# A change to a kernel

A Trainium2 kernel in raw Bass. Each change is traced through the code before it is run; then its result is given, and at the end why.

## The inputs

From the reference program:

~~~python
D_MODEL = 1024
BATCH = 1
SEQ = 512
DEPTH = 1
HEAD_DIM = 64
N_ATTN_HEADS = 8
ATTN_WIDTH = N_ATTN_HEADS * HEAD_DIM
N_CONV_GROUPS = 8
CONV_WIDTH = D_MODEL - ATTN_WIDTH
CONV_K = 3
IN_WIDTH = 3 * ATTN_WIDTH + 3 * CONV_WIDTH
DILATED_BRANCHES = ((128, 1), (512, 4), (2048, 16))
MAX_HALF = max(w // 2 for w, _ in DILATED_BRANCHES)
Q_BLOCK = 128
N_EXPERTS = 32
TOP_K = 4
D_FF = D_MODEL
SWIGLU_ALPHA = 1.702
SWIGLU_LIMIT = 7.0
EXPERT_BLOCK = 256
RMS_EPS = 1e-5
NEG_INF = -1e30
kernel_name = "hybrid_dilated_attn_shortconv_moe_encoder"
_drawn_inputs = setup_inputs
def setup_inputs(seed: int = 0) -> dict:
    key = jax.random.key(seed)
    ks = jax.random.split(key, 16)
    f32 = jnp.float32
    def gain(k, n):
        return jnp.ones((DEPTH, n), f32) + 0.02 * jax.random.normal(k, (DEPTH, n), f32)
    return {
        "x": jax.random.normal(ks[0], (BATCH, SEQ, D_MODEL), f32),
        "mix_norm_g": gain(ks[1], D_MODEL),
        "w_in": jax.random.normal(ks[2], (DEPTH, D_MODEL, IN_WIDTH), f32) * D_MODEL ** -0.5,
        "conv_w": jax.random.normal(ks[3], (DEPTH, CONV_K, CONV_WIDTH), f32) * CONV_K ** -0.5,
        "attn_out_norm_g": gain(ks[4], ATTN_WIDTH),
        "conv_out_norm_g": gain(ks[5], CONV_WIDTH),
        "w_out": jax.random.normal(ks[6], (DEPTH, D_MODEL, D_MODEL), f32) * D_MODEL ** -0.5,
        "ffn_norm_g": gain(ks[7], D_MODEL),
        "w_router": jax.random.normal(ks[8], (DEPTH, D_MODEL, N_EXPERTS), f32) * D_MODEL ** -0.5,
        "b_router": 0.01 * jax.random.normal(ks[9], (DEPTH, N_EXPERTS), f32),
        "w_gate_up": jax.random.normal(ks[10], (DEPTH, N_EXPERTS, D_MODEL, 2 * D_FF), f32) * D_MODEL ** -0.5,
        "b_gate_up": 0.01 * jax.random.normal(ks[11], (DEPTH, N_EXPERTS, 2 * D_FF), f32),
        "w_down": jax.random.normal(ks[12], (DEPTH, N_EXPERTS, D_FF, D_MODEL), f32) * D_FF ** -0.5,
        "b_down": 0.01 * jax.random.normal(ks[13], (DEPTH, N_EXPERTS, D_MODEL), f32),
        "final_norm_g": jnp.ones((D_MODEL,), f32) + 0.02 * jax.random.normal(ks[14], (D_MODEL,), f32),
    }
def setup_inputs(seed=0):
    import zlib
    import numpy as np
    out = dict(_drawn_inputs(seed))
    spreads = {}
    factors = {'b_gate_up': 8.0, 'b_down': 8.0, 'final_norm_g': 2.873}
    for name, (base, spread) in spreads.items():
        noise = np.random.default_rng([zlib.crc32(name.encode()), seed]).standard_normal(out[name].shape)
        drawn = base * np.exp(spread * noise) if base else spread * noise
        out[name] = __import__('jax').numpy.asarray(drawn.astype(out[name].dtype))
    for name, factor in factors.items():
        out[name] = (out[name] * factor).astype(out[name].dtype)
    return out
~~~

## The kernel

This version passes the check below. Parts that the changes do not touch are left out, as marked.

~~~python
from contextlib import ExitStack
import math
import concourse.bass as bass
from concourse import mybir
P = 128
F32 = mybir.dt.float32
F32R = mybir.dt.float32r
I32 = mybir.dt.int32
U32 = mybir.dt.uint32
ALU = mybir.AluOpType
ACT = mybir.ActivationFunctionType
AX = mybir.AxisListType
SEQ, D_MODEL = 512, 1024
TT = SEQ // P
KD = D_MODEL // P
HEADS, HEAD_DIM = 8, 64
AW = HEADS * HEAD_DIM
CW = D_MODEL - AW
NA, NC_ = AW // P, CW // P
BRANCHES = ((128, 1), (512, 4), (2048, 16))
# ... lines 21 to 35 left out
GROUP = 32
GROUPS = TILE // GROUP
QUARTER = D_MODEL // 4
COLS = P // GROUP
ROUNDS = -(-SEQ // TILE)
# ... lines 41 to 54 left out
def build(nc, x, mix_norm_g, w_in, conv_w, attn_out_norm_g, conv_out_norm_g, w_out, ffn_norm_g,
# ... lines 56 to 61 left out
    xn_rows = nc.dram_tensor("xn_rows", (SEQ, D_MODEL), F32, kind="Internal").ap()
    lists = nc.dram_tensor("lists", (ROWS, 4), U32, kind="Internal").ap()
    sum_rows = nc.dram_tensor("sum_rows", (SEQ, D_MODEL), F32, kind="Internal").ap()
# ... lines 65 to 67 left out
    def sem(name):
        return ctx.enter_context(nc.semaphore(name))
# ... lines 70 to 75 left out
    with ctx:
# ... lines 77 to 81 left out
        ident = sb("ident", [P, P])
# ... lines 83 to 87 left out
        ss_x, std_x, rstd_x = (stats[:, TT * i:TT * i + TT] for i in range(3))
# ... lines 89 to 92 left out
        max_s = sb("max_s", [P, HEADS * TT])
        neg_max = sb("neg_max", [P, HEADS * TT])
        den = sb("den", [P, HEADS * TT])
        rden = sb("rden", [P, HEADS * TT])
# ... lines 97 to 103 left out
        K, W = 1024, 896
        merged = overlay(0, ("merged", [P, KD, SEQ], F32))
        sq_x = overlay(0, ("sq_x", [P, D_MODEL], F32))
        xnT_hi, xnT_lo = overlay(16 * K, ("xnT_hi", [P, KD, SEQ], F32R), ("xnT_lo", [P, KD, SEQ], F32R))
        qk_hi, qk_lo = overlay(48 * K, ("qk_hi", [P, 2, 2, SEQ], F32R), ("qk_lo", [P, 2, 2, SEQ], F32R))
        v_sb = overlay(64 * K, ("v_sb", [P, TT, AW], F32))
        x_sb = overlay(64 * K, ("x_sb", [P, TT, D_MODEL], F32))
        probs, pT = overlay(80 * K, ("probs", [P, TT, SEQ], F32), ("pT", [P, 2, TT, SEQ], F32))
        diff, step4, step16, seen, seen_b, seen_c = overlay(
            80 * K, ("diff", [P, W], I32), ("step4", [P, W], I32), ("step16", [P, W], I32),
            ("seen", [P, W], F32), ("seen_b", [P, W], F32), ("seen_c", [P, W], F32))
        absd, log_m, bias_h, gb_sb, gc_sb, u_sb, z_sb, sq_sb, tap = overlay(
            104 * K, ("absd", [P, W], F32), ("log_m", [P, W], F32), ("bias_h", [P, 2, W], F32),
            ("gb_sb", [P, SEQ], F32), ("gc_sb", [P, SEQ], F32), ("u_sb", [P, 2, SEQ], F32),
            ("z_sb", [P, SEQ + 2], F32), ("sq_sb", [P, 2, SEQ], F32), ("tap", [P, SEQ], F32))
        mT_hi, mT_lo = overlay(16 * K, ("mT_hi", [P, KD, SEQ], F32R), ("mT_lo", [P, KD, SEQ], F32R))
        x1 = overlay(48 * K, ("x1", [P, TT, D_MODEL], F32))
        x1T = overlay(64 * K, ("x1T", [P, KD, SEQ], F32))
# ... lines 122 to 138 left out
                                ("x_got", [P, D_MODEL], F32))
        gate_in, lin_in, sig_in = overlay(
            48 * K, ("gate_in", [P, GROUPS, QUARTER], F32), ("lin_in", [P, GROUPS, QUARTER], F32),
            ("sig_in", [P, GROUPS, QUARTER], F32))
        y_out, raw_c, raw_d = overlay(64 * K, ("y_out", [P, D_MODEL], F32), ("raw_c", [P, 2, CHUNK], F32),
                                      ("raw_d", [P, 1, CHUNK], F32))
        b_dn, b_row, b_gu, raw_a, raw_e = overlay(98 * K, ("b_dn", [P, 2 * D_FF], F32), ("b_row", [P, 2, QUARTER], F32),
                                     ("b_gu", [P, 2, QUARTER], F32), ("raw_a", [P, 2, CHUNK], F32),
                                     ("raw_e", [P, 1, CHUNK], F32))
        g_fin_row = overlay(92 * K, ("g_fin_row", [P, D_MODEL], F32))
        with ExitStack() as expert_banks:
            gu_bank = expert_banks.enter_context(nc.psum_tensor("gu_bank", [P, GROUPS, 512], F32))
        bank = [ctx.enter_context(nc.psum_tensor(f"bank{i}", [P, 512], F32)) for i in range(8)]
        x_loaded = [sem(f"x_loaded{t}") for t in range(TT)]
        x_again = sem("x_again")
        params_loaded = sem("params_loaded")
        g_mix_loaded = sem("g_mix_loaded")
# ... lines 156 to 161 stand in the diff
        xT_turned, xnT_hi_ready, xnT_lo_ready = sem("xT_turned"), sem("xnT_hi_ready"), sem("xnT_lo_ready")
        front_hi, front_lo, mix_half_used = sem("front_hi"), sem("front_lo"), sem("mix_half_used")
        first_loaded = [sem("first_loaded0"), sem("first_loaded1")]
        first_hi, first_lo = sem("first_hi"), sem("first_lo")
        sums_taken = sem("sums_taken")
        proj_ready, proj_hi_ready, proj_taken = sem("proj_ready"), sem("proj_hi_ready"), sem("proj_taken")
        scores_ready, scores_taken = sem("scores_ready"), sem("scores_taken")
        max_ready, exp_ready, probs_ready = sem("max_ready"), sem("exp_ready"), sem("probs_ready")
        probs_turned, pT_act_ready, pT_dve_ready = sem("probs_turned"), sem("pT_act_ready"), sem("pT_dve_ready")
        pair_ready, pair_taken = sem("pair_ready"), sem("pair_taken")
        sq_attn_ready, sq_attn_summed = sem("sq_attn_ready"), sem("sq_attn_summed")
        conv_ready = sem("conv_ready")
        sq_conv_ready, sq_conv_summed = sem("sq_conv_ready"), sem("sq_conv_summed")
        var_g_ready, std_g_ready = sem("var_g_ready"), sem("std_g_ready")
        mT_hi_ready, mT_lo_ready = sem("mT_hi_ready"), sem("mT_lo_ready")
        mix_ready, mix_taken = sem("mix_ready"), sem("mix_taken")
        x1_turned, x1T_act_ready, x1T_dve_ready = sem("x1_turned"), sem("x1T_act_ready"), sem("x1T_dve_ready")
# ... lines 179 to 218 left out
        def later(first, b, step):
            return first if isinstance(b, int) and b == 0 else b * step + first
        assert BODY * JOB == TURNS * RAW
# ... lines 222 to 255 left out
        def _(sp):
            for t in range(TT):
                sp.dma_start(x_sb[:, t, :], x[0, t * P:(t + 1) * P, :]).then_inc(x_loaded[t], 16)
# ... lines 259 to 281 left out
            def wait_slot(m, b, turns):
# ... lines 283 to 290 left out
                elif m == RAW_FRONT:
# ... lines 292 to 294 left out
                    sp.wait_ge(scores_taken, HEADS * TT)
# ... lines 296 to 321 left out
            sp.wait_ge(extra_ready, 1)
            sp.wait_ge(lists_ready, 16 * TT * TOPK)
            sp.dma_start(g_fin_row[:, :], final_norm_g.partition_broadcast(P)).then_inc(g_fin_loaded, 16)
            stored, used = (fixed(sp, later(FIRST * n, count, BODY * n)) for n in (16, JOB))
            sp.wait_ge(y_stored, stored)
            sp.wait_ge(w_used, used)
            for t in range(TT):
                sp.dma_start(raw01[:, t, 0:D_MODEL], sum_rows[t * P:(t + 1) * P, :]).then_inc(sum_loaded[t], 16)
            for t in range(TT):
                sp.wait_ge(out_ready, t + 1)
                sp.dma_start(out[0, t * P:(t + 1) * P, :], raw01[:, t, 0:D_MODEL]).then_inc(out_stored, 16)
            sp.wait_ge(out_stored, 16 * TT)
        @block.gpsimd
        def _(pool):
            steps = 0
            def made(ins):
                nonlocal steps
                steps += 1
# ... lines 340 to 367 stand in the diff
                    pool.wait_ge(scores_taken, (h - 1) * TT)
# ... lines 369 to 375 stand in the diff
                     (conv_c[:, 0, :], conv_w[0, 0].rearrange("(k p) -> p k", p=P)),
                     (conv_c[:, 1, :], conv_w[0, 1].rearrange("(k p) -> p k", p=P)),
                     (conv_c[:, 2, :], conv_w[0, 2].rearrange("(k p) -> p k", p=P)),
                     (g_ffn_row[:, :], ffn_norm_g[0].partition_broadcast(P)),
                     (b_r[:, :], b_router[0].partition_broadcast(P)),
                     (w_r[:, :, :], w_router[0].rearrange("(k p) e -> p k e", p=P))]
            for dst, src in per_p:
                pool.dma_start(dst, src, allow_slow_non_contiguous=True).then_inc(params_loaded, 16)
            def convolve(c):
                dst = merged[:, NA + c, :]
                pool.wait_ge(proj_taken, conv_tile(CONV_DONE[c]) + 1)
                made(pool.tensor_tensor(z_sb[:, 1:SEQ + 1], gc_sb[:, :], u_sb[:, c % 2, :], ALU.mult))
                made(pool.tensor_scalar(dst, z_sb[:, 0:SEQ], conv_c[:, 0, c:c + 1], None, ALU.mult))
                for i in (1, 2):
                    made(pool.tensor_scalar(tap[:, :], z_sb[:, i:SEQ + i], conv_c[:, i, c:c + 1], None, ALU.mult))
                    made(pool.tensor_tensor(dst, dst, tap[:, :], ALU.add))
                pool.tensor_tensor(dst, dst, gb_sb[:, :], ALU.mult).then_inc(conv_ready, 1)
                pool.wait_ge(conv_ready, c + 1)
            pool.wait_ge(params_loaded, 16 * 9)
            for h in range(1, HEADS):
                bias(h)
# ... lines 397 to 400 left out
            pool.wait_ge(scores_ready, HEADS * TT)
# ... lines 402 to 405 left out
            made(pool.memset(empty[:, :], NONE))
            pool.dma_start(lists.rearrange("(p r) c -> p (r c)", p=P), empty[:, :]).then_inc(lists_emptied, 16)
            pool.iota(iota_e[:, :], pattern=[[1, E]], base=0, channel_multiplier=0,
                      allow_small_or_imprecise_dtypes=True).then_inc(consts_made, 1)
            pool.iota(base_e[:, :], pattern=[[LIST, E]], base=0, channel_multiplier=0,
                      allow_small_or_imprecise_dtypes=True).then_inc(consts_made, 1)
            pool.iota(token[:, :], pattern=[[P, TT]], base=-NONE, channel_multiplier=1,
                      allow_small_or_imprecise_dtypes=True).then_inc(consts_made, 1)
            made(pool.memset(before[:, :], 1.0))
            pool.affine_select(out=before[:, :], in_=before[:, :], compare_op=ALU.is_gt, fill=0.0, base=0,
                               pattern=[[1, P]], channel_multiplier=-1).then_inc(consts_made, 1)
            made(pool.memset(entry[:, :, :], 0))
            pool.iota(entry[:, :, 0].bitcast(I32), pattern=[[P, TT], [0, TOPK]], base=0, channel_multiplier=1)\
                .then_inc(entry_made, 1)
            wait_used(pool, N_FRONT - 1)
            pool.iota(iota_n[:, :], pattern=[[1, TILE]], base=0, channel_multiplier=0,
                      allow_small_or_imprecise_dtypes=True).then_inc(iota_n_made, 1)
            pool.memset(x_got[:, :], 0.0).then_inc(x_got_cleared, 1)
            for t in range(2, TT):
                pool.wait_ge(xn_scaled, t + 1)
                pool.tensor_tensor(xn[:, t, :], xn[:, t, :], g_ffn_row[:, :], ALU.mult).then_inc(xn_pool_ready, 1)
            last_token = pool.to_reg(SEQ - 1)
# ... lines 428 to 431 left out
            def gather(j):
                row, lists_, turned = list_row(j), fixed(pool, j * 16 - 16), fixed(pool, j * 2)
# ... lines 434 to 437 left out
                pool.wait_ge(got_turned, turned)
# ... lines 439 to 443 left out
            def scatter(j, after):
# ... lines 445 to 448 left out
                pool.indirect_dma_start(out=sum_rows, in_=y_out[0:TILE, :], in_offset=None,
                                        out_offset=bass.IndirectOffsetOnAxis(ap=scatter_list[0:TILE, 0:1], axis=0),
                                        bounds_check=last_token, oob_is_err=False,
                                        compute_op=ALU.add).then_inc(y_stored, 16)
# ... lines 453 to 483 left out
            job(1)
            count = bodies(pool)
            with pool.Fori(0, count) as b:
                for n in range(FIRST, FIRST + BODY):
                    job(n, b)
            end = fixed(pool, later(FIRST, count, BODY))
            dn_loads = fixed(pool, later(FIRST * 16, count, BODY * 16))
            row = scatter(end - 2, lambda: list_row(end - 1))
            pool.wait_ge(b_dn_loaded, dn_loads)
            load_scatter_list(end - 1, row)
            spread_dn()
            stored = scatter(end - 1, lambda: fixed(pool, end * 16))
            pool.wait_ge(y_stored, stored)
            pool.wait_ge(x_gathered, stored)
        @block.scalar
        def _(act):
            act.dma_start(g_mix[:, :], mix_norm_g[0].rearrange("(k p) -> p k", p=P),
# ... lines 501 to 514 stand in the diff
                    wait_used(act, s - SPLIT_FRONT)
                act.activation(hi01[:, s % SPLIT_FRONT, :], raw01[:, s % RAW_FRONT, :], ACT.Copy)\
                   .then_inc(front_hi, 1)
            def split_first(n):
                act.wait_ge(first_loaded[n], 16)
                act.activation(first_half(hi01, n), first_half(raw01, n), ACT.Copy)\
                   .then_inc(first_hi if n == 0 else front_hi, 1)
            split_first(0)
            act.wait_ge(g_mix_loaded, 16)
            for k in range(KD):
                act.wait_ge(xT_turned, k + 1)
                act.activation(xnT_hi[:, k, :], bank[k][:, :], ACT.Copy, scale=g_mix[:, k:k + 1])\
                   .then_inc(xnT_hi_ready, 1)
            split_first(1)
            split_front(1)
            def take(s, n):
                i, kind = first_tile[s] + n, chunks[s][0]
                if kind != "qk":
# ... lines 533 to 540 left out
            def take_pair(p):
# ... lines 542 to 546 left out
                act.activation(sq_sb[:, 0, :], merged[:, p, :], ACT.Square).then_inc(sq_attn_ready, 1)
            def square_conv(c):
# ... lines 549 to 551 left out
                act.activation(sq_sb[:, 1, :], merged[:, NA + c, :], ACT.Square).then_inc(sq_conv_ready, 1)
            for h in range(HEADS):
# ... lines 554 to 558 left out
                for t in range(TT):
                    act.activation(probs[:, t, :], probs[:, t, :], ACT.Exp, bias=neg_max[:, h * TT + t:h * TT + t + 1],
                                   scale=HEAD_DIM ** -0.5, accum_out=den[:, h * TT + t:h * TT + t + 1])\
# ... lines 562 to 574 left out
            def load_bias_gu(j):
# ... lines 576 to 580 left out
                act.dma_start(b_row[0:P:GROUP, :, :], row.rearrange("o (two q n) -> (o q) two n", two=2, q=COLS))\
# ... lines 582 to 602 left out
            act.activation(std_g, std_g, ACT.Sqrt).then_inc(std_g_ready, 1)
            act.wait_ge(probs_turned, HEADS * TT)
# ... lines 605 to 608 left out
            def square_x1(t):
# ... lines 610 to 613 left out
                act.activation(sq_x1[:, :], x1[:, t, :], ACT.Square, accum_out=ss_1[:, t:t + 1])\
# ... lines 615 to 629 left out
            act.activation(std_1, std_1, ACT.Sqrt).then_inc(std_1_ready, 1)
# ... lines 631 to 643 left out
            def turned(j, dst, bank_ready, ready):
# ... lines 645 to 658 left out
            turned(0, xT, got_turned, xT_ready)
            sigmoid(0)
            def job(n, b=0):
# ... lines 662 to 666 left out
                turned(j + 1, xT, got_turned, xT_ready)
                sigmoid(j)
            turned(1, xT, got_turned, xT_ready)
# ... lines 670 to 675 left out
            scale_y(end - 2)
            load_bias_dn(end - 1)
            scale_y(end - 1)
            act.activation(std_f[:, 0:1], ss_1[:, 0:1], ACT.Sqrt)
            for t in range(TT):
                act.wait_ge(sum_loaded[t], 16)
                if t:
                    act.wait_ge(ss_f_ready, t)
                act.activation(y_out[:, :], raw01[:, t, 0:D_MODEL], ACT.Square, accum_out=ss_f[:, t:t + 1])\
                   .then_inc(ss_f_ready, 1)
                act.wait_ge(var_f_ready, t + 1)
                act.activation(std_f[:, t:t + 1], std_f[:, t:t + 1], ACT.Sqrt).then_inc(std_f_ready, 1)
        @block.vector
        def _(dve):
            steps = 0
            def did(ins):
                nonlocal steps
# ... lines 693 to 706 stand in the diff
                   .then_inc(var_x_ready, 1)
                dve.wait_ge(std_x_ready, t + 1)
                dve.reciprocal(rstd_x[:, t:t + 1], std_x[:, t:t + 1]).then_inc(rstd_x_ready, 1)
                dve.wait_ge(rstd_x_ready, t + 1)
                dve.tensor_scalar(x_sb[:, t, :], x_sb[:, t, :], rstd_x[:, t:t + 1], None, ALU.mult)\
                   .then_inc(x_scaled, 1)
            def split_front(s):
                dve.wait_ge(front_hi, s + 1)
                dve.wait_ge(front_loaded[s % RAW_FRONT], front_loads(s))
                if s >= SPLIT_FRONT:
                    wait_used(dve, s - SPLIT_FRONT)
                dve.tensor_tensor(lo01[:, s % SPLIT_FRONT, :], raw01[:, s % RAW_FRONT, :],
                                  hi01[:, s % SPLIT_FRONT, :], ALU.subtract).then_inc(front_lo, 1)
            def split_first(n):
                dve.wait_ge(first_loaded[n], 16)
                dve.wait_ge(first_hi if n == 0 else front_hi, 1)
                dve.tensor_tensor(first_half(lo01, n), first_half(raw01, n), first_half(hi01, n), ALU.subtract)\
# ... lines 724 to 726 left out
            for k in range(KD):
                dve.wait_ge(xnT_hi_ready, k + 1)
                dve.scalar_tensor_tensor(xnT_lo[:, k, :], bank[k][:, :], g_mix[:, k:k + 1], xnT_hi[:, k, :],
                                         ALU.mult, ALU.subtract).then_inc(xnT_lo_ready, 1)
# ... lines 731 to 734 left out
                if kind == "conv":
                    c = sum(x[0] == "conv" for x in chunks[:s]) * 2 + n
                    name, ch = CONV_TILES[c]
                    dst = {"gb": gb_sb[:, :], "gc": gc_sb[:, :], "u": u_sb[:, ch % 2, :]}[name]
                    if ch and name != "u" or name == "u" and ch > 1:
                        dve.wait_ge(conv_ready, ch if name != "u" else ch - 1)
                    dve.wait_ge(proj_ready, i + 1)
                    dve.tensor_copy(dst, bank[i % 2][:, :]).then_inc(proj_taken, 1)
                    return
                if kind == "v":
                    dve.wait_ge(proj_ready, i + 1)
                    dve.tensor_copy(v_sb[:, n, (s - 1) * 2 * P:s * 2 * P], bank[i % 2][:, 0:2 * P]).then_inc(proj_taken, 1)
                    return
                dve.wait_ge(proj_hi_ready, splits_to(i))
                b = chunks[s][1] % 2
                dve.tensor_tensor(qk_lo[:, b, n, :], bank[i % 2][:, :], qk_hi[:, b, n, :], ALU.subtract)\
                   .then_inc(proj_taken, 1)
# ... lines 752 to 759 stand in the diff
                if h:
                    dve.wait_ge(probs_turned, h * TT)
                for t in range(TT):
                    dve.wait_ge(scores_ready, h * TT + t + 1)
                    shift = (TT - 1 - t) * P
                    dve.tensor_tensor_reduce(probs[:, t, :], bank[2 + t % 2][:, :], bias_h[:, h % 2, shift:shift + SEQ],
                                             1.0, -3.0e38, ALU.add, ALU.max, max_s[:, h * TT + t:h * TT + t + 1])\
                       .then_inc(scores_taken, 1)
                dve.wait_ge(scores_taken, (h + 1) * TT)
                cols = slice(h * TT, (h + 1) * TT)
                dve.tensor_scalar(neg_max[:, cols], max_s[:, cols], -HEAD_DIM ** -0.5, None, ALU.mult)\
                   .then_inc(max_ready, 1)
                if h:
                    take(s - 1, 1)
                split_front(s + 1)
                dve.wait_ge(exp_ready, (h + 1) * TT)
                did(dve.reciprocal(rden[:, cols], den[:, cols]))
                for t in range(TT):
                    dve.tensor_scalar(probs[:, t, :], probs[:, t, :], rden[:, h * TT + t:h * TT + t + 1], None,
                                      ALU.mult).then_inc(probs_ready, 1)
# ... lines 780 to 789 left out
            def split_merged(k):
                dve.wait_ge(mT_hi_ready, k + 1)
                dve.scalar_tensor_tensor(mT_lo[:, k, :], merged[:, k, :], g_merge[:, k:k + 1], mT_hi[:, k, :],
                                         ALU.mult, ALU.subtract).then_inc(mT_lo_ready, 1)
# ... lines 794 to 800 left out
            dve.tensor_reduce(ss_g, bank[7][:, 0:TT * KD].rearrange("p (t g k) -> p t g k", t=TT, g=2),
                                  AX.X, ALU.add).then_inc(sums_taken, 1)
            dve.wait_ge(sums_taken, 1)
            dve.tensor_scalar(std_g, ss_g, 1.0 / AW, EPS, ALU.mult, ALU.add).then_inc(var_g_ready, 1)
            dve.wait_ge(std_g_ready, 1)
            did(dve.reciprocal(rstd_g, std_g))
            split_front(N_IN + 2)
            dve.wait_ge(x_again, 16 * TT)
            for t in range(TT):
                for n in range(2):
                    dve.wait_ge(mix_ready, 2 * t + n + 1)
                    dst = x1[:, t, n * 512:(n + 1) * 512]
                    dve.scalar_tensor_tensor(dst, bank[2 * t + n][:, :], rstd_g[:, 2 * t:2 * t + 1], dst,
                                             ALU.mult, ALU.add).then_inc(mix_taken, 1)
            split_front(N_IN + 3)
            for k in range(KD):
                ins = dve.tensor_scalar(w_r[:, k, :], w_r[:, k, :], g_ffn[:, k:k + 1], None, ALU.mult)
            ins.then_inc(w_r_ready, 1)
            def add_conv(t):
                for n in range(2):
                    dve.wait_ge(mix_ready, 2 * TT + 2 * t + n + 1)
                    dve.wait_ge(mix_taken, 2 * TT)
                    dst = x1[:, t, n * 512:(n + 1) * 512]
                    dve.scalar_tensor_tensor(dst, bank[2 * t + n][:, :], rstd_g[:, 2 * t + 1:2 * t + 2], dst,
                                             ALU.mult, ALU.add).then_inc(mix_taken, 1)
            def take_x1T(t):
                dve.wait_ge(x1_turned, 2 * t + 2)
                dve.tensor_copy(x1T[:, TT:KD, t * P:(t + 1) * P],
                                bank[2 * t + 1][:, :].rearrange("p (k n) -> p k n", k=TT)).then_inc(x1T_dve_ready, 1)
            add_conv(0)
            add_conv(1)
            take_x1T(0)
            add_conv(2)
            take_x1T(1)
            add_conv(3)
            take_x1T(2)
            take_x1T(3)
            dve.wait_ge(ss_1_ready, TT)
            dve.tensor_scalar(std_1, ss_1, 1.0 / D_MODEL, EPS, ALU.mult, ALU.add).then_inc(var_1_ready, 1)
# ... lines 840 to 846 stand in the diff
                                             ALU.mult, ALU.add))
                did(dve.max(top_v[:, t, :], logits[:, t, :]))
                did(dve.max_index(top_i[:, t, :], top_v[:, t, :], logits[:, t, :]))
                did(dve.tensor_copy(top_f[:, t, :], top_i[:, t, 0:TOPK]))
                did(dve.tensor_tensor(chosen[:, t, :, :], iota_e[:, :].unsqueeze(1).to_broadcast([P, TOPK, E]),
                                      top_f[:, t, :].unsqueeze(2).to_broadcast([P, TOPK, E]), ALU.is_equal))
                dve.tensor_reduce(mask[:, t, :], chosen[:, t, :, :].rearrange("p k e -> p e k"), AX.X, ALU.add)\
                   .then_inc(mask_ready, 1)
            dve.tensor_tensor(gexp[:, :, :], top_v[:, :, 0:TOPK], top_v[:, :, 0:1].to_broadcast([P, TT, TOPK]),
                              ALU.subtract).then_inc(gate_shift_ready, 1)
            def gain_xn(t):
                dve.wait_ge(xn_scaled, t + 1)
                dve.tensor_tensor(xn[:, t, :], xn[:, t, :], g_ffn_row[:, :], ALU.mult).then_inc(xn_dve_ready, 1)
            gain_xn(0)
            dve.wait_ge(router_ready, TT)
            dve.wait_ge(rank_ready, 1)
            dve.wait_ge(mask_ready, TT)
            did(dve.tensor_tensor(rank[:, :, :], bank[1][:, 0:TT * E].rearrange("p (t e) -> p t e", t=TT),
                                  base_e[:, :].unsqueeze(1).to_broadcast([P, TT, E]), ALU.add))
            dve.wait_ge(iota_n_made, 1)
            for t in range(TT):
                dve.tensor_scalar(pick[:, t, :], iota_n[:, :], rank[:, t, 0:1], mask[:, t, 0:1],
                                  ALU.is_equal, ALU.mult).then_inc(pick_ready, 1)
            gain_xn(1)
            dve.tensor_tensor(token_1[:, :], token[:, :], mask[:, :, 1], ALU.mult).then_inc(pick_1_ready, 1)
            for t in range(TT):
                dve.tensor_scalar(pick_1[:, t, :], iota_n[:, :], float(LIST), rank[:, t, 1:2],
                                  ALU.add, ALU.is_equal).then_inc(pick_1_ready, 1)
            for t in range(TT):
                did(dve.tensor_tensor(chosen_p[:, t, :, :], chosen[:, t, :, :],
                                      rank[:, t, :].unsqueeze(1).to_broadcast([P, TOPK, E]), ALU.mult))
            dve.wait_ge(places_1_ready, 1)
            dve.tensor_scalar(gather_list[0:TILE, 0:1], bank[4][0:TILE, 0:1], float(NONE), None, ALU.add)\
               .then_inc(list_1_ready, 1)
            did(dve.tensor_reduce(dest_f[:, :], chosen_p[:, :, :, :].rearrange("p t k e -> p (t k) e"), AX.X, ALU.add))
            did(dve.tensor_copy(dest[:, :], dest_f[:, :]))
            dve.wait_ge(gate_exp_ready, 1)
            did(dve.tensor_reduce(gsum[:, 0, :], gexp[:, :, :], AX.X, ALU.add))
            did(dve.reciprocal(gsum[:, 1, :], gsum[:, 0, :]))
            dve.wait_ge(entry_made, 1)
            for t in range(TT):
                ins = dve.tensor_scalar(entry[:, t * TOPK:(t + 1) * TOPK, 1].bitcast(F32), gexp[:, t, :],
                                        gsum[:, 1, t:t + 1], None, ALU.mult)
            ins.then_inc(entry_ready, 1)
            dve.wait_ge(counts_ready, 1)
            did(dve.tensor_reduce(cnt_f[:, 0:1], bank[5][:, 0:E], AX.X, ALU.max))
            did(dve.tensor_scalar(cnt_f[:, 1:2], cnt_f[:, 0:1], float(TILE), None, ALU.is_gt))
            for r in range(2, ROUNDS):
                did(dve.scalar_tensor_tensor(cnt_f[:, 1:2], cnt_f[:, 0:1], float(r * TILE), cnt_f[:, 1:2],
                                             ALU.is_gt, ALU.add))
            dve.tensor_copy(extra_sb[:, :], cnt_f[:, 1:2]).then_inc(extra_ready, 1)
            def spread_gu():
                dve.stream_shuffle(b_gu[:, :, :], b_row[:, :, :], [0] * GROUP).then_inc(b_gu_spread, 1)
            def clamp(j, used):
# ... lines 901 to 907 left out
                dve.tensor_tensor(gate_in[:, :, :], gu_bank[:, :, 0:QUARTER], gate_b, ALU.add)
                dve.tensor_tensor(lin_in[:, :, :], gu_bank[:, :, QUARTER:2 * QUARTER], lin_b, ALU.add)\
# ... lines 910 to 914 left out
            def gate(j):
                dve.wait_ge(gate_clamped, j + 1)
                dve.wait_ge(lin_clamped, j + 1)
                dve.scalar_tensor_tensor(lin_in[:, :, :], lin_in[:, :, :], 1.0, gate_in[:, :, :],
                                         ALU.add, ALU.mult)\
# ... lines 920 to 922 left out
                dve.tensor_tensor(lin_in[:, :, :], lin_in[:, :, :], sig_in[:, :, :], ALU.mult).then_inc(act_ready, 1)
# ... lines 924 to 929 left out
            def take_y(j, used):
# ... lines 931 to 935 left out
                dve.tensor_tensor(y_out[0:TILE, 0:512], bank[4][0:TILE, :], b_dn[0:TILE, 0:512], ALU.add)
                dve.tensor_tensor(y_out[0:TILE, 512:768], bank[5][0:TILE, 0:QUARTER],
                                  b_dn[0:TILE, 512:768], ALU.add)
                for g, (bank_, col) in enumerate(places):
                    ins = dve.tensor_tensor(y_out[g * GROUP:(g + 1) * GROUP, 768:1024], bank_[TILE:P, col:col + QUARTER],
                                            b_dn[TILE:P, 768:1024], ALU.add)
# ... lines 942 to 963 left out
            take_y(end - 1, later(FIRST * JOB, count, BODY * JOB))
            dve.wait_ge(g_fin_loaded, 16)
            for t in range(TT):
                dve.wait_ge(ss_f_ready, t + 1)
                dve.tensor_scalar(std_f[:, t:t + 1], ss_f[:, t:t + 1], 1.0 / D_MODEL, EPS, ALU.mult, ALU.add)\
                   .then_inc(var_f_ready, 1)
                dve.wait_ge(std_f_ready, t + 1)
                dve.reciprocal(rstd_f[:, t:t + 1], std_f[:, t:t + 1]).then_inc(rstd_f_ready, 1)
                dve.wait_ge(rstd_f_ready, t + 1)
                row = raw01[:, t, 0:D_MODEL]
                dve.scalar_tensor_tensor(row, row, rstd_f[:, t:t + 1], g_fin_row[:, :], ALU.mult, ALU.mult)\
                   .then_inc(out_ready, 1)
        @block.tensor
        def _(pe):
            def product(dst, a_hi, a_lo, b_hi, b_lo, start, stop):
                pe.matmul(dst, a_hi, b_hi, start=start, stop=False)
                pe.matmul(dst, a_hi, b_lo, start=False, stop=False)
# ... lines 981 to 987 stand in the diff
                    if t == TT - 1:
                        ins.then_inc(xT_turned, 1)
            def project(s, n, first=0, last=KD):
                i = first_tile[s] + n
                if i == 0:
                    pe.wait_ge(first_lo, 1)
                elif n == 0 or i == 1:
                    pe.wait_ge(front_lo, s + 1)
                if i >= 2:
                    pe.wait_ge(proj_taken, i - 1)
                hi = hi01[:, s % 2, :].rearrange("p (k n) -> p k n", k=KD)
                lo = lo01[:, s % 2, :].rearrange("p (k n) -> p k n", k=KD)
                for k in range(first, last):
                    if i == 0:
                        pe.wait_ge(xnT_lo_ready, k + 1)
                    if chunks[s][0] == "v":
                        cols = slice(n * P, (n + 1) * P)
                        ins = product(bank[i % 2][:, 0:2 * P], xnT_hi[:, k, cols], xnT_lo[:, k, cols],
                                      hi[:, k, :], lo[:, k, :], k == 0, k == KD - 1)
                    else:
                        cols = slice(n * P, (n + 1) * P)
# ... lines 1009 to 1015 left out
            def attend(p):
# ... lines 1017 to 1020 left out
                for c in range(TT):
                    for half in range(2):
                        h = 2 * p + half
                        ins = pe.matmul(bank[6][half * HEAD_DIM:(half + 1) * HEAD_DIM, :],
                                        v_sb[:, c, h * HEAD_DIM:(h + 1) * HEAD_DIM], pT[:, half, c, :],
# ... lines 1026 to 1034 left out
            for h in range(HEADS):
                s = 3 + h
                rows, pair = slice(HEAD_DIM * (h % 2), HEAD_DIM * (h % 2) + HEAD_DIM), h // 2 % 2
                pe.wait_ge(proj_taken, first_tile[[0, 3, 5, 7][h // 2]] + 2)
                for t in range(TT):
# ... lines 1040 to 1042 left out
                    q = slice(t * P, (t + 1) * P)
                    product(bank[2 + t % 2][:, :], qk_hi[rows, pair, 0, q], qk_lo[rows, pair, 0, q],
                            qk_hi[rows, pair, 1, :], qk_lo[rows, pair, 1, :], True, True).then_inc(scores_ready, 1)
# ... lines 1046 to 1049 left out
                for c in range(TT):
# ... lines 1051 to 1054 left out
                    for t in range(TT):
                        ins = pe.transpose(bank[4 + c % 2][:, t * P:(t + 1) * P], probs[:, t, c * P:(c + 1) * P],
                                           ident[:, :])
# ... lines 1058 to 1069 left out
            def turn_x1(t):
                pe.wait_ge(mix_taken, 2 * TT + 2 * t + 2)
                for g in range(2):
                    for k in range(TT):
                        ins = pe.transpose(bank[2 * t + g][:, k * P:(k + 1) * P],
                                           x1[:, t, (g * TT + k) * P:(g * TT + k + 1) * P], ident[:, :])
# ... lines 1076 to 1083 left out
            for half in range(2):
                if half == 0:
                    pe.wait_ge(proj_taken, first_tile[N_IN])
                    pe.wait_ge(pair_taken, NA)
                for c in range(2):
                    s = N_IN + 2 * half + c
# ... lines 1090 to 1092 left out
                    pe.wait_ge(mT_lo_ready, 4 * half + 2 * c + 2)
                    for t in range(TT):
                        for n in range(2):
# ... lines 1096 to 1100 left out
                            if half == 1 and c == 0:
                                pe.wait_ge(mix_taken, b + 1)
                            if half == 1 and c == 1 and n == 0 and t >= 2:
                                turn_x1(t - 2)
                            for i in range(2):
                                k, q, cols = 4 * half + 2 * c + i, slice(t * P, (t + 1) * P), \
                                    slice(i * D_MODEL + n * 512, i * D_MODEL + (n + 1) * 512)
                                ins = product(bank[b][:, :], mT_hi[:, k, q], mT_lo[:, k, q], hi01[:, s % 2, cols],
                                              lo01[:, s % 2, cols], c == 0 and i == 0, c == 1 and i == 1)
                            if c == 1:
                                ins.then_inc(mix_ready, 1)
                    if c == 0:
                        ins.then_inc(mix_half_used, 1)
            pe.wait_ge(w_r_ready, 1)
            route(0)
            turn_x1(2)
            route(1)
# ... lines 1118 to 1124 stand in the diff
                if t < TT - 1:
                    pe.matmul(bank[1][:, (t + 1) * E:TT * E], ones[:, :],
                              mask[:, t, :].unsqueeze(1).to_broadcast([P, TT - 1 - t, E]), start=False, stop=False)
                else:
                    ins.then_inc(rank_ready, 1)
            for t in range(TT):
                ins = pe.matmul(bank[5][:, 0:E], ones[:, :], mask[:, t, :], start=t == 0, stop=t == TT - 1)
            ins.then_inc(counts_ready, 1)
            pe.wait_ge(router_ready, TT)
            for t in range(TT):
                pe.wait_ge(pick_ready, t + 1)
                if t < 2:
                    pe.wait_ge(xn_dve_ready, t + 1)
                else:
                    pe.wait_ge(xn_pool_ready, t - 1)
                for k in range(KD):
                    ins = pe.matmul(bank[6 + k // TT][:, (k % TT) * TILE:(k % TT + 1) * TILE], xn[:, t, k * P:(k + 1) * P],
                                    pick[:, t, :], start=t == 0 and k % TT == 0,
# ... lines 1143 to 1154 left out
            def turn(src, done):
                for g in range(2):
                    for k in range(TT):
                        ins = pe.transpose(bank[6 + g][:, k * TILE:(k + 1) * TILE],
                                           src[0:TILE, (g * TT + k) * P:(g * TT + k + 1) * P],
                                           ident[0:TILE, 0:TILE])
                    ins.then_inc(done, 1)
            def gate_up(m, i, loads):
# ... lines 1163 to 1166 left out
                for r in range(GROUPS):
                    for c in range(COLS):
                        ins = pe.matmul(gu_bank[c * GROUP:(c + 1) * GROUP, r, :], xT[:, i, r * GROUP:(r + 1) * GROUP],
                                        w[:, c], start=first, stop=last)
                ins.then_inc(w_used, 1)
            def down(m, i, loads):
                pe.wait_ge(w_loaded[m % RAW], loads)
                w = raw_slot(m % RAW)
                for h in range(2):
                    k = 2 * i + h
                    first, last = k == 0, k == KD - 1
                    for r in range(GROUPS):
                        bank_, cols = bank[4 + r // 2], slice(r % 2 * QUARTER, (r % 2 + 1) * QUARTER)
                        at = h * D_MODEL + r * QUARTER
                        for c in range(GROUPS):
                            pe.matmul(bank_[c * GROUP:(c + 1) * GROUP, cols], aT[:, k, c * GROUP:(c + 1) * GROUP],
                                      w[:, at:at + QUARTER], start=first and r % 2 == 0, stop=last and r > 0)
                        at = h * D_MODEL + GROUPS * QUARTER
                        ins = pe.matmul(bank_[TILE:P, cols], aT[:, k, r * GROUP:(r + 1) * GROUP],
# ... lines 1186 to 1218 left out
_OUTS = [((1, SEQ, D_MODEL), 'float32')]
# ... lines 1220 to 1236 left out
~~~

## The check

Each version is built for the chip and then run in the instruction-level simulator with its race detector on. The run must end, and the outputs must be finite and agree with the reference within bounds. A version can fail by a data race, a semaphore race, a deadlock, NaN or inf, wrong values, a read of memory that it has not written, or a refusal by the build. The simulator fills memory that was never written with NaN and refuses most reads of bytes that still belong to an earlier tile.

## Change 1, to the kernel above

~~~diff
--- before.py
+++ after.py
@@ -156,6 +156,8 @@
         front_loaded = [sem(f"front_loaded{i}") for i in range(RAW_FRONT)]
         consts_made = sem("consts_made")
         bits_ready, bias_ready = sem("bits_ready"), sem("bias_ready")
+        ident_cleared, ident_made = sem("ident_cleared"), sem("ident_made")
+        near_ready, log_m_made = sem("near_ready"), sem("log_m_made")
         pool_step, dve_step, act_step = sem("pool_step"), sem("dve_step"), sem("act_step")
         ss_x_ready, var_x_ready, std_x_ready = sem("ss_x_ready"), sem("var_x_ready"), sem("std_x_ready")
         rstd_x_ready, x_scaled, ones_made = sem("rstd_x_ready"), sem("x_scaled"), sem("ones_made")
@@ -340,28 +342,22 @@
                 ins.then_inc(pool_step, 1)
                 pool.wait_ge(pool_step, steps)
             pool.memset(ones[:, :], 1.0).then_inc(ones_made, 1)
+            pool.memset(ident[:, :], 0.0).then_inc(ident_cleared, 1)
             pool.iota(diff[:, :], pattern=[[-1, W]], base=(TT - 1) * P, channel_multiplier=1).then_inc(consts_made, 1)
-            pool.memset(ident[:, :], 0.0).then_inc(pool_step, 1)
-            steps += 1
-            pool.wait_ge(pool_step, steps)
-            pool.affine_select(out=ident[:, :], in_=ident[:, :], compare_op=ALU.not_equal, fill=1.0, base=0,
-                               pattern=[[-1, P]], channel_multiplier=1).then_inc(consts_made, 1)
             pool.memset(z_sb[:, :], 0.0).then_inc(consts_made, 1)
-            half = [w // 2 for w, _ in BRANCHES]
+            assert BRANCHES[2][0] // 2 >= SEQ
             pool.wait_ge(bits_ready, 3)
-            made(pool.tensor_scalar(seen[:, :], absd[:, :], float(half[0]), None, ALU.is_le))
-            for step, reach in ((step4, half[1]), (step16, half[2])):
-                made(pool.tensor_scalar(seen_b[:, :], step[:, :], 0, None, ALU.is_equal))
-                if reach < SEQ:
-                    made(pool.tensor_scalar(seen_c[:, :], absd[:, :], float(reach), None, ALU.is_le))
-                    made(pool.tensor_tensor(seen_b[:, :], seen_b[:, :], seen_c[:, :], ALU.mult))
-                made(pool.tensor_tensor(seen[:, :], seen[:, :], seen_b[:, :], ALU.add))
+            made(pool.tensor_scalar(seen_b[:, :], step16[:, :], 0, None, ALU.is_equal))
+            pool.wait_ge(near_ready, 2)
+            made(pool.tensor_tensor(seen[:, :], seen[:, :], seen_b[:, :], ALU.add))
+            made(pool.tensor_tensor(seen[:, :], seen[:, :], seen_c[:, :], ALU.add))
             inv = HEAD_DIM ** 0.5
             made(pool.tensor_scalar(log_m[:, :], seen[:, :], 0.0, MASKED, ALU.is_equal, ALU.mult))
             for m in range(2, len(BRANCHES) + 1):
                 made(pool.tensor_scalar(seen_b[:, :], seen[:, :], float(m), math.log(m) * inv,
                                         ALU.is_equal, ALU.mult))
-                made(pool.tensor_tensor(log_m[:, :], log_m[:, :], seen_b[:, :], ALU.add))
+                pool.tensor_tensor(log_m[:, :], log_m[:, :], seen_b[:, :], ALU.add).then_inc(log_m_made, 1)
+                pool.wait_ge(log_m_made, m - 1)
             def bias(h):
                 slope = 2.0 ** (-8.0 * (h + 1) / HEADS)
                 if h >= 2:
@@ -369,7 +365,6 @@
                 made(pool.tensor_scalar(bias_h[:, h % 2, :], absd[:, :], -slope * HEAD_DIM ** 0.5, None, ALU.mult))
                 pool.tensor_tensor(bias_h[:, h % 2, :], bias_h[:, h % 2, :], log_m[:, :], ALU.add)\
                     .then_inc(bias_ready, 1)
-            bias(0)
             per_p = [(g_merge[:, 0:NA], attn_out_norm_g[0].rearrange("(k p) -> p k", p=P)),
                      (g_merge[:, NA:KD], conv_out_norm_g[0].rearrange("(k p) -> p k", p=P)),
                      (g_ffn[:, :], ffn_norm_g[0].rearrange("(k p) -> p k", p=P)),
@@ -501,14 +496,16 @@
                           allow_slow_non_contiguous=True).then_inc(g_mix_loaded, 16)
             act.wait_ge(ones_made, 1)
             act.activation(std_x[:, 0:1], ones[:, 0:1], ACT.Sqrt)
-            for t in range(TT):
-                act.wait_ge(x_loaded[t], 16)
+            for t in range(TT + 1):
+                if t < TT:
+                    act.wait_ge(x_loaded[t], 16)
+                    if t:
+                        act.wait_ge(ss_x_ready, t)
+                    act.activation(sq_x[:, :], x_sb[:, t, :], ACT.Square, accum_out=ss_x[:, t:t + 1])\
+                       .then_inc(ss_x_ready, 1)
                 if t:
-                    act.wait_ge(ss_x_ready, t)
-                act.activation(sq_x[:, :], x_sb[:, t, :], ACT.Square, accum_out=ss_x[:, t:t + 1])\
-                   .then_inc(ss_x_ready, 1)
-                act.wait_ge(var_x_ready, t + 1)
-                act.activation(std_x[:, t:t + 1], std_x[:, t:t + 1], ACT.Sqrt).then_inc(std_x_ready, 1)
+                    act.wait_ge(var_x_ready, t)
+                    act.activation(std_x[:, t - 1:t], std_x[:, t - 1:t], ACT.Sqrt).then_inc(std_x_ready, 1)
             def split_front(s):
                 act.wait_ge(front_loaded[s % RAW_FRONT], front_loads(s))
                 if s >= SPLIT_FRONT:
@@ -693,14 +690,38 @@
                 steps += 1
                 ins.then_inc(dve_step, 1)
                 dve.wait_ge(dve_step, steps)
-            dve.wait_ge(consts_made, 1)
-            dve.tensor_scalar(step4[:, :], diff[:, :], BRANCHES[1][1] - 1, None, ALU.bitwise_and)\
-               .then_inc(bits_ready, 1)
-            dve.tensor_scalar(step16[:, :], diff[:, :], BRANCHES[2][1] - 1, None, ALU.bitwise_and)\
-               .then_inc(bits_ready, 1)
-            did(dve.tensor_copy(absd[:, :], diff[:, :]))
-            dve.scalar_tensor_tensor(absd[:, :], absd[:, :], -1.0, absd[:, :], ALU.mult, ALU.max)\
-               .then_inc(bits_ready, 1)
+            place, turned = absd[:, 0:GROUP], absd[:, GROUP:2 * GROUP]
+            did(dve.memset(place[:, 0:1], 0.0))
+            wide = 1
+            while wide < GROUP:
+                did(dve.tensor_scalar(place[:, wide:2 * wide], place[:, 0:wide], float(wide), None, ALU.add))
+                wide *= 2
+            did(dve.transpose(turned, place))
+            dve.wait_ge(ident_cleared, 1)
+            for q in range(P // GROUP):
+                rows = slice(q * GROUP, (q + 1) * GROUP)
+                dve.tensor_scalar(ident[rows, rows], place[rows, :], turned[rows, 0:1], None, ALU.is_equal)\
+                   .then_inc(ident_made, 1)
+            half = [w // 2 for w, _ in BRANCHES]
+            def distances():
+                dve.wait_ge(consts_made, 1)
+                dve.tensor_scalar(step4[:, :], diff[:, :], BRANCHES[1][1] - 1, None, ALU.bitwise_and)\
+                   .then_inc(bits_ready, 1)
+                dve.tensor_scalar(step16[:, :], diff[:, :], BRANCHES[2][1] - 1, None, ALU.bitwise_and)\
+                   .then_inc(bits_ready, 1)
+                did(dve.tensor_copy(absd[:, :], diff[:, :]))
+                dve.scalar_tensor_tensor(absd[:, :], absd[:, :], -1.0, absd[:, :], ALU.mult, ALU.max)\
+                   .then_inc(bits_ready, 1)
+            def near():
+                dve.wait_ge(bits_ready, 3)
+                dve.tensor_scalar(seen[:, :], absd[:, :], float(half[0]), None, ALU.is_le).then_inc(near_ready, 1)
+                did(dve.tensor_scalar(seen_c[:, :], absd[:, :], float(half[1]), None, ALU.is_le))
+                dve.scalar_tensor_tensor(seen_c[:, :], step4[:, :], 0.0, seen_c[:, :], ALU.is_equal, ALU.mult)\
+                   .then_inc(near_ready, 1)
+            def first_bias():
+                dve.wait_ge(log_m_made, len(BRANCHES) - 1)
+                dve.scalar_tensor_tensor(bias_h[:, 0, :], absd[:, :], -2.0 ** (-8.0 / HEADS) * HEAD_DIM ** 0.5,
+                                         log_m[:, :], ALU.mult, ALU.add).then_inc(bias_ready, 1)
             for t in range(TT):
                 dve.wait_ge(ss_x_ready, t + 1)
                 dve.tensor_scalar(std_x[:, t:t + 1], ss_x[:, t:t + 1], 1.0 / D_MODEL, EPS, ALU.mult, ALU.add)\
@@ -752,8 +773,11 @@
             for s in range(3):
                 for n in range(tiles_of[s]):
                     take(s, n)
+                    if s == 0:
+                        (distances, near)[n]()
                 if s < 2:
                     split_front(s + 2)
+            first_bias()
             for h in range(HEADS):
                 s = 3 + h
                 dve.wait_ge(bias_ready, h + 1)
@@ -840,7 +864,7 @@
             dve.wait_ge(std_1_ready, 1)
             dve.reciprocal(rstd_1, std_1).then_inc(rstd_1_ready, 1)
             dve.wait_ge(rstd_1_ready, 1)
-            dve.wait_ge(consts_made, 7)
+            dve.wait_ge(consts_made, 6)
             for t in range(TT):
                 dve.wait_ge(router_ready, t + 1)
                 did(dve.scalar_tensor_tensor(logits[:, t, :], bank[2 * t][:, 0:E], rstd_1[:, t:t + 1], b_r[:, :],
@@ -981,7 +1005,7 @@
                 return pe.matmul(dst, a_lo, b_hi, start=False, stop=stop)
             for t in range(TT):
                 if t == 0:
-                    pe.wait_ge(consts_made, 2)
+                    pe.wait_ge(ident_made, P // GROUP)
                 pe.wait_ge(x_scaled, t + 1)
                 for k in range(KD):
                     ins = pe.transpose(bank[k][:, t * P:(t + 1) * P], x_sb[:, t, k * P:(k + 1) * P], ident[:, :])
@@ -1118,7 +1142,7 @@
             turn_x1(3)
             route(2)
             route(3)
-            pe.wait_ge(consts_made, 7)
+            pe.wait_ge(consts_made, 6)
             for t in range(TT):
                 pe.wait_ge(mask_ready, t + 1)
                 ins = pe.matmul(bank[1][:, t * E:(t + 1) * E], before[:, :], mask[:, t, :], start=t == 0, stop=t == TT - 1)
~~~

### Trace

1. The hunks in order.
 - Semaphores: adds `ident_cleared`, `ident_made`, `near_ready`, `log_m_made`.
 - Pool head: `ident` is only cleared. Its `affine_select` (one `consts_made` increment) goes. The three-branch count becomes `seen_b` from `step16` plus two adds of `seen`, `seen_b`, `seen_c`. The `log_m` adds now increment `log_m_made`.
 - Pool: `bias(0)` goes.
 - Scalar: the `Square`/`Sqrt` loop is skewed by one tile over `sq_x`, `ss_x`, `std_x`.
 - Vector head: builds `ident` by quadrants through `place` and `turned` in `absd`; defines `distances`, `near`, `first_bias`.
 - Vector projections: calls those three; `first_bias` writes `bias_h[:, 0, :]` and increments `bias_ready`.
 - `consts_made` waits go from 7 to 6 (vector and tensor); the tensor engine's first wait becomes `ident_made` at 4.

2. `consts_made` count. Increments are now: iota of `diff` 1, `z_sb` 2, `iota_e` 3, `base_e` 4, `token` 5, `before` 6. The waits for 6 therefore need all of them. `distances` waits for 1, and `diff` is issued before the `z_sb` memset on the same engine; the Trainium skill states GpSimd's queue to be strict FIFO, and both increments come from that one engine. The value 1 belongs to `diff`. Nothing wrong here.

3. Identity values. `place[:, 0:1]` is 0, then `wide` = 1, 2, 4, 8, 16 fills columns 1, 2:4, 4:8, 8:16, 16:32. Each goes through `did`, which waits for its own step, so every read follows its write. All partitions hold 0..31. `dve.transpose(turned, place)` works in 32x32 blocks on VectorE, so on partition p `turned[p, 0]` is p mod 32. For q = 3, `ident[96:128, 96:128]` becomes (column == p mod 32), the diagonal. Off-diagonal blocks are the memset zeros, ordered by `dve.wait_ge(ident_cleared, 1)`. The pointer scalar and input start in the same quadrant. The tensor engine needs 4 increments, all from VectorE. Correct.

4. Does reuse of `absd` clash? It sits at 104K to 107.5K; `x_sb` is 64K to 80K. Readers of `place` and `turned` are vector instructions only, and `distances` overwrites `absd` later on the same engine, behind its waits for `rstd_x_ready`, whose increments follow those readers. Other engines read `absd` only behind `bits_ready` 3 or later. Closed.

5. Scalar loop. t=0: Square of tile 0, `ss_x_ready` 1. t=1: waits `ss_x_ready` 1, Square of tile 1, then waits `var_x_ready` 1 and takes the root of column 0. t=4: no load, waits `var_x_ready` 4, root of column 3. Vector trip 0 needs `ss_x_ready` 1, raises `var_x_ready` to 1, then waits `std_x_ready` 1, which comes after Square of tile 1; that Square needs only its load and `ss_x_ready` 1. No cycle. Scaling `x_sb[:, t, :]` follows its Square through `ss_x_ready`. Closed.

6. Mask count. `near` gives `seen` = |d| <= 64 and `seen_c` = (step4 == 0) * (|d| <= 256). Pool gives `seen_b` = (step16 == 0), whose reach 1024 exceeds 512, as the new assert says. The sum matches the removed code. Pool waits `bits_ready` 3 before `step16` and `near_ready` 2 before adding. Inside `near`, `seen_c` goes through `did` before its reread, and `dve.wait_ge(bits_ready, 3)` covers `absd` and `step4`. Values agree.

7. Could the new placement deadlock? `distances` and `near` follow takes of chunk 0, tiles 0 and 1 (`(distances, near)[n]` needs `tiles_of[0]` at most 2; that definition is left out, though chunk 0 is used as a pair for heads 0 and 1 through `first_tile[[0, 3, 5, 7][h // 2]] + 2`). Those takes rest on the scalar and tensor engines and on weight loads; the printed lines give no dependence on the Pool mask chain. Pool then completes `log_m` with `log_m_made` 2, and `first_bias` waits for exactly 2. No cycle appears.

8. Overlay reuse. `probs` covers 80K to 88K and `pT` 88K to 104K, over `diff`, the step tiles and the `seen` tiles. Head 0 writes `probs` on VectorE after `first_bias`, which has waited `log_m_made` 2. Pool's last reads of `step16`, `seen` and `seen_b` come at or before that increment, each waited. `pT` comes later still, from `probs`. Closed.

9. `first_bias` value: -2.0 ** (-1) * 8 = -4, times `absd`, plus `log_m`; the old `bias(0)` had slope 0.5 and the same -4. Equal.

10. Who increments `bias_ready`? VectorE in `first_bias` (`.then_inc(bias_ready, 1)`), and Pool in `bias(h)` for h = 1..7. In the earlier version Pool made all eight, so value 1 meant slot 0. Question: is Pool's h = 1 increment held until `first_bias` has finished? Pool's path after `log_m_made` 2 is the parameter DMAs, `pool.wait_ge(params_loaded, 16 * 9)`, then `bias(1)`. Its guard is `if h >= 2:` with `scores_taken`, so h = 1 has no wait on VectorE. It writes slot 1, reads `absd` and `log_m`, and increments.

11. The waits on it. Vector head 0: `dve.wait_ge(bias_ready, h + 1)`, that is 1. Two unordered increments, VectorE's own for slot 0 and Pool's for slot 1, can each supply that 1. If Pool's lands first, the wait passes while `first_bias` is still in flight, and `tensor_tensor_reduce` reads `bias_h[:, 0, shift:shift + SEQ]`.

12. Does program order on VectorE, or another wait, rescue it? The Trainium skill states that a same-engine read after write on VectorE is not made safe by the DRAIN and needs a semaphore. Between the two stands only `dve.wait_ge(scores_ready, 1)`, whose producer waits on projections, not on the bias. So nothing else orders the read. Head 1's wait for 2 needs both increments, and from head 2 on Pool waits `scores_taken` 4 or more, so those values are settled. The fault is the wait for value 1. The suspicion does not close.

13. Other new semaphores: `near_ready` and `ident_made` are raised by VectorE alone, `log_m_made` and `ident_cleared` by Pool alone. None has two unordered producers.

14. Weighing. Arithmetic, counts, overlays and progress hold. The single fault is `bias_ready`, now raised by two engines with no order between the first two increments, while head 0 waits for 1. The ambiguity exists on every schedule, even one where the timing delivers `first_bias` first and the numbers come out right. The resulting unprotected read of slot 0 is a consequence of that ambiguous wait, so a semaphore race is the expected first report, ahead of a data race.

Verdict before the run: it fails with a semaphore race (chance of passing: 8 in 100).

### Result

The version failed with a semaphore race.

~~~text
SemaphoreRace: Pool (I-431) increments semaphore 113:bias_ready from 1 to 2 and is not ordered after DVE (I-1255)'s wait for it >= 1, which can be met by DVE (I-1253) (incremented it to 1) and also by this update: on hardware the wait may pass after either.
~~~

## Trying a fix

Steps 10 and 11 found it: the DVE increment to 1 is `first_bias`, the wait for at least 1 is head 0's, and Pool's increment from 1 to 2 is `bias(1)`. Pool needs a wait for `first_bias` before that increment, which keeps the total of 8 for every other wait.

~~~diff
--- before.py
+++ after.py
@@ -388,4 +388,5 @@
                 pool.wait_ge(conv_ready, c + 1)
             pool.wait_ge(params_loaded, 16 * 9)
+            pool.wait_ge(bias_ready, 1)
             for h in range(1, HEADS):
                 bias(h)
~~~

Pool's first `bias_ready` increment now follows a wait that only `first_bias` can meet, so it is ordered after the increment that head 0 counts. Later increments follow on Pool. The new risk is a cycle: `first_bias` needs `log_m_made` at 2, raised earlier on Pool, and the takes of chunks 0 to 2, which in the printed lines need nothing later from Pool. Left-out waits on `consts_made` remain a small risk. Chance of passing: 88 in 100.

The patched version passed the check.

The run confirms that the one added wait on Pool removes the report, and the check found no second fault; the patched version was not run on a chip. It cures the fault: `bias(1)` is now ordered behind `first_bias`. It gives up the overlap of `bias(1)` with `first_bias` and with any VectorE work still ahead of it. The printed lines show no other wait to mend.

## Why change 1 failed

The rule that decides the case: an increment that a `>=` wait did not count, and that could meet the wait in place of one it counted, must be ordered after the wait, or after the increments that it counted. Before the change Pool made all eight increments in its own order, so 1 could only mean slot 0.

A chip could be harmed: if Pool's increment came first, the wait would no longer cover `first_bias`. That order was not run.

The trace in hindsight. The forecast was right, by the real cause. Steps 10 to 12 decided it, and they hold.

The numbers of steps 3 and 8 hold on a recount: `wide` = 1, 2, 4, 8, 16 fills columns 1, 2:4, 4:8, 8:16 and 16:32, and [P, 4, 512] F32 is 8K and [P, 2, 4, 512] is 16K per partition, so `probs` covers 80K to 88K and `pT` 88K to 104K.

Step 7 rested partly on left-out lines for chunk 0's tile count. The patched version settles its progress doubt for the simulator, even with Pool now waiting for `first_bias`.

To carry over. When one of a semaphore's increments moves to another engine, list every wait on it and check that no value can be reached by the other engine's unordered increment; if one can, order the other engine's increment after the moved increment or after the wait that counts it, or give the moved producer its own semaphore and lower the remaining waits.
